# A change to a kernel

A Trainium2 kernel in raw Bass. Each change is traced through the code before it is run; then its result is given, and at the end why.

## The inputs

From the reference program:

~~~python
D_MODEL = 1024
BATCH = 1
SEQ = 256
DEPTH = 1
GRID_W = 64
CTX_LEN = 256
EPS = 1e-6
ROPE_THETA = 10000.0
Q_BLOCK = 128
DIFF_HEADS = 4
DIFF_HEAD_DIM = 64
DIFF_V_DIM = 2 * DIFF_HEAD_DIM
DIFF_WIDTH = DIFF_HEADS * DIFF_V_DIM
DIFF_SCALE = DIFF_HEAD_DIM ** -0.5
MLA_HEADS = 4
MLA_NOPE = 128
MLA_ROPE = 64
MLA_V = 128
MLA_Q_RANK = 256
MLA_KV_RANK = 128
MLA_WIDTH = MLA_HEADS * MLA_V
MLA_SCALE = (MLA_NOPE + MLA_ROPE) ** -0.5
MIX_WIDTH = DIFF_WIDTH + MLA_WIDTH
ROPE_PAIRS = DIFF_HEAD_DIM // 4
IN_SPLITS = (DIFF_HEADS * 2 * DIFF_HEAD_DIM,
             DIFF_HEADS * 2 * DIFF_HEAD_DIM,
             DIFF_HEADS * DIFF_V_DIM,
             MLA_Q_RANK,
             MLA_KV_RANK,
             MLA_ROPE)
IN_COLS = sum(IN_SPLITS)
N_EXPERTS = 32
TOP_K = 4
D_FF = 1024
SWIGLU_LIMIT = 7.0
SWIGLU_ALPHA = 1.702
MOE_BLOCK = 128
PLE_DIM = 256
MIX_WIDTH_2 = D_MODEL
POOL_WIDTH = MIX_WIDTH_2 // 2
POOL_WINDOWS = (2, 4, 8, 16)
N_POOL_GROUPS = len(POOL_WINDOWS)
def setup_inputs(seed=0):
    out = dict(first_inputs(seed))
    for name, value in second_inputs(seed + 1).items():
        if name != "x":
            out[name + "_2"] = value
    return out
def setup_inputs(seed=0):
    import zlib
    import numpy as np
    out = dict(_drawn_inputs(seed))
    spreads = {}
    factors = {'attn_norm_w': 3.856,
     'q_norm_w': 8.0,
     'kv_norm_w': 8.0,
     'lambda_q1': 4.064,
     'lambda_q2': 64.0,
     'lambda_k2': 3.886,
     'subln_w': 12.773,
     'router_b': 26.702,
     'b1': 28.535,
     'b2': 35.641,
     'attn_sinks_2': 5.295,
     'ln1_b_2': 2.892,
     'ln2_b_2': 3.158,
     'b_ple_gate_2': 8.0,
     'ffn_norm_w': 4.26}
    for name, (base, spread) in spreads.items():
        noise = np.random.default_rng([zlib.crc32(name.encode()), seed]).standard_normal(out[name].shape)
        drawn = base * np.exp(spread * noise) if base else spread * noise
        out[name] = __import__('jax').numpy.asarray(drawn.astype(out[name].dtype))
    for name, factor in factors.items():
        out[name] = (out[name] * factor).astype(out[name].dtype)
    return out
~~~

## The kernel

This version passes the check below. Parts that the changes do not touch are left out, as marked.

~~~python
from contextlib import ExitStack
import concourse.bass as bass
from concourse import mybir
F32 = mybir.dt.float32
F32R = mybir.dt.float32r
I32 = mybir.dt.int32
U32 = mybir.dt.uint32
ALU = mybir.AluOpType
ACT = mybir.ActivationFunctionType
AX = mybir.AxisListType.X
P = 128
D = 1024
KD = D // P
T = 256
NT = T // P
EPS = 1e-6
H = 4
DQ, DK, DV, CQ, CKV, KR = 0, 512, 1024, 1536, 1792, 1920
IN_COLS = 1984
Q_RANK, KV_RANK, NOPE, ROPE = 256, 128, 128, 64
# ... lines 21 to 23 left out
KEYS = 2 * T
# ... lines 25 to 31 left out
IN2 = 1280
# ... lines 33 to 35 left out
QH, KVH, HD = 8, 2, 64
SLOPES = [2.0 ** (-8.0 * (h + 1) / QH) for h in range(QH)]
SLOTS = 12
SLOT = 2048
# ... lines 40 to 51 left out
BACK = ([("w_in2", k) for k in range(KD)] + [("w_out2", j) for j in range(4)]
        + [("w_ple", 0)] + [("ff1", 0)] + [c for j in range(13) for c in (("ff1", j + 1), ("ff2", j))]
        + [("ff1", 14), ("gate", 0), ("ff2", 13), ("ff1", 15), ("gate", 1), ("ff2", 14), ("ff2", 15), ("gate", 2), ("gate", 3)])
CHUNK = {c: n for n, c in enumerate(FRONT)}
# ... lines 56 to 68 stand in the diff
for _c, _n in CHUNK.items():
    if _n < N_BEFORE:
        SLOT_OF[_c], USE_OF[_c], AFTER[_c] = _n % SLOTS, _n // SLOTS + 1, _n - SLOTS + 1
# ... lines 72 to 74 left out
        SLOT_OF[_c], USE_OF[_c] = _s, len(range(_s, N_FRONT, SLOTS)) + _m // BACK_SLOTS + 1
# ... lines 76 to 81 left out
FRONT_TILES = (
    ["cT"] + [f"hT{k}" for k in range(KD)] + ["vecT", "ada0", "modT"]
    + [f"proj{t}_{c}" for t in range(2) for c in (1, 2, 3)]
    + ["proj2_3", "proj3_3"] + [f"proj{t}_{c}" for t in (2, 3) for c in (0, 1, 2)]
    + [f"dkT{h}" for h in range(H)] + ["dqT0", "dqT1"] + ["ckvT", "krT", "cqT"]
# ... lines 87 to 101 stand in the diff
    for i in range(n_units + 3):
        for what, u in (("score", i), ("mix", i - 1), ("turn", i - 2), ("value", i - 3)):
# ... lines 104 to 106 left out
for _what, _u in skewed_order(len(UNITS)):
    if _what == "score":
        FRONT_TILES += [f"s{_u}_{c}" for c in range(2 if UNITS[_u][0] == "d" else 1)]
    elif _what != "mix":
        FRONT_TILES.append(f"{'pT' if _what == 'turn' else 'av'}{_u}")
    if _what == "value" and _u == 3:
# ... lines 113 to 124 stand in the diff
    def put(name, bank):
        at[name] = (bank, held[bank])
        held[bank] += 1
    for part in (FRONT_TILES, BACK_TILES):
# ... lines 129 to 141 left out
def build(nc, a, out):
    with ExitStack() as ctx:
        address = {}
        def sb(name, shape, dt=F32):
# ... lines 146 to 151 left out
        def over(name, shape, place, skip=0):
            return nc.alloc_sbuf_tensor_at(name, shape, F32, offset=address[place] + 4 * skip)
        sems, count = {}, {}
        def sem(name):
            if name not in sems:
                sems[name] = ctx.enter_context(nc.semaphore(name))
                count[name] = 0
            return sems[name]
        banks = [ctx.enter_context(nc.psum_tensor(f"bank{i}", [P, 512], F32)) for i in range(8)]
        ring = sb("ring", [P, SLOTS, SLOT])
        ident = sb("ident", [P, P])
        ones = sb("ones", [P, P])
# ... lines 164 to 168 left out
        cT = sb("cT", [P, KD, 32])
        vecT = sb("vecT", [P, 16])
# ... lines 171 to 174 left out
        lam = sb("lam", [P, 8])
        rope_cos = sb("rope_cos", [P, NT, 64])
        rope_sin = sb("rope_sin", [P, NT, 32])
        stat = sb("stat", [P, 64])
        sq = sb("sq", [P, D])
        ropet = sq[:].rearrange("p (a c) -> p a c", a=2)
        dq = sb("dq", [P, NT, 512])
        dk = sb("dk", [P, 4, 512])
        dv = sb("dv", [P, 4, 512])
# ... lines 184 to 187 left out
        dqT = sb("dqT", [P, H, T])
# ... lines 189 to 240 left out
        bands = hT[:, 4:8, :].rearrange("p g (k t) -> p g k t", k=NT)
        w_pool = cq[:].rearrange("p t (g c) -> p (t g) c", g=2)
        p_tok = ckv[:].rearrange("p (t a) c -> p t (a c)", t=NT)
        neg_dist = kr[:, 0:2, :, :].rearrange("p t a c -> p (t a c)")
        sinks = kr[:, 2, 0, 0:QH]
        b_gate = dv[:, 0:2, :].rearrange("p t c -> p (t c)")
        x2 = xc[:, 2:4, :]
        u_tok, q_tok = dk[:, 0:2, :], dk[:, 2:4, :]
        k_tok = dq[:, 0, :].rearrange("p (t h a c) -> p t h a c", t=NT, h=KVH, a=2)
        v_tok = dq[:, 1, 0:2 * KVH * HD].rearrange("p (t c) -> p t c", t=NT)
# ... lines 251 to 257 stand in the diff
        wide = dk[:, 0:2, :]
        pT = sq[:, 512:1024].rearrange("p (k t) -> p k t", k=2)
        ple = xn[:, 0:2, :]
        bn = sb("bn", [P, NT, 2, 6])
        pick = over("pick", [2 * E, P], "csig")
# ... lines 263 to 268 stand in the diff
        in_hi_b = over("in_hi_b", [P, 2, SLOT], "bc")
        in_lo = {k: over(f"in_lo{k}", [P, SLOT], "ring", SLOT_OF["w_in", k] * SLOT) for k in range(SPLIT_FROM, KD)}
        tok_hi = over("tok_hi", [P, KD, KEYS], "xn")
        tok_lo = over("tok_lo", [P, KD, KEYS], "hT")
        x_hi = over("x_hi", [P, KD, T], "xn", 2 * D)
        x_lo = over("x_lo", [P, KD, T], "hT")
# ... lines 275 to 284 left out
        def full(name):
            return sem(f"bank_full{tile_at[name][0]}")
        def drained(name):
            return sem(f"bank_drained{tile_at[name][0]}")
        def use(name):
            return tile_at[name][1]
        def bank(name):
            return banks[tile_at[name][0]]
        def claim(pe, name):
            if use(name):
                pe.wait_ge(drained(name), use(name))
            return bank(name)
        def take(eng, name):
            eng.wait_ge(full(name), use(name) + 1)
            return bank(name)
        def wait_read(eng, name):
            eng.wait_ge(drained(name), use(name) + 1)
        def stepper(eng, link):
            def step(ins, name=None, tile=None, wait=True):
                if tile is not None:
                    s, v = drained(tile), use(tile) + 1
                else:
                    s = sem(name or link)
                    count[name or link] += 1
                    v = count[name or link]
                ins.then_inc(s, 1)
                if wait:
                    eng.wait_ge(s, v)
            return step
        def ring_wait(eng, chunk):
            eng.wait_ge(sem(f"landed{SLOT_OF[chunk]}"), 16 * USE_OF[chunk])
        def slot(chunk):
            return ring[:, SLOT_OF[chunk], :]
        def used_wait(eng, chunk):
            kind, k = chunk
            if kind == "w_ple":
                eng.wait_ge(full("ple1_1"), use("ple1_1") + 1)
            elif kind == "ff1":
                eng.wait_ge(full(f"part{k}"), use(f"part{k}") + 1)
            elif kind == "ff2" and k < 15:
                eng.wait_ge(sem("wide_used"), k + 1)
            elif chunk == ("ff2", 15):
                eng.wait_ge(full("wide1_1"), use("wide1_1") + 1)
# ... lines 328 to 334 stand in the diff
            n = k - SPLIT_FROM
            return in_hi_a[:, n, 0:IN_COLS] if n < SLOTS - KD else in_hi_b[:, n - (SLOTS - KD), 0:IN_COLS]
        def splits_at(j):
            return [SPLIT.index(c) for c in SPLIT_IN_BLOCK[j]]
# ... lines 339 to 368 stand in the diff
                return a["w_ada"][0, k * P:(k + 1) * P, t * SLOT:(t + 1) * SLOT], slice(0, SLOT), None
            if kind == "w_in":
# ... lines 371 to 385 left out
        def load_chunk(sp, chunk):
            src, cols, parts = source(*chunk)
# ... lines 388 to 391 left out
            if b >= BACK_SLOTS:
                used_wait(sp, BACK[b - BACK_SLOTS])
            elif AFTER[chunk] > 0:
                sp.wait_ge(sem("ring_freed"), AFTER[chunk])
            sp.dma_start(dst, src).then_inc(sem(f"landed{SLOT_OF[chunk]}"), 16)
# ... lines 397 to 468 left out
                    pe.wait_ge(sem("bias_split"), 2)
# ... lines 470 to 540 left out
        def dve_pair(dve, n, pair, which):
# ... lines 542 to 574 left out
            for q in range(4):
                t, c = divmod(q, 2)
                dve.wait_ge(moe("mixed", which), n * 4 + (q + 1))
                cols = slice(c * 512, c * 512 + 512)
# ... lines 579 to 599 left out
        def _(pool):
            step = stepper(pool, "pool_link")
            step(pool.memset(ident[:], 0.0))
            step(pool.affine_select(out=ident[:], in_=ident[:], compare_op=ALU.not_equal, fill=1.0, base=0,
                                    pattern=[[-1, P]], channel_multiplier=1), "consts")
# ... lines 605 to 610 stand in the diff
                    pool.dma_start(mrows[i:97 + i:32, t, :], src).then_inc(sem("bada_in" if t else "bada0_in"), 16)
            pool.dma_start(rb[:], a["router_b"]).then_inc(sem("router_in"), 16)
# ... lines 613 to 623 left out
            for at in (0, E):
                pool.dma_start(b1raw[at:at + E, :], a["b1"][0]).then_inc(sem("bias_in"), 16)
                pool.dma_start(b2raw[at:at + E, :], a["b2"][0]).then_inc(sem("bias_in"), 16)
            pool.wait_ge(sem("hf_done"), 2 * NT)
            for dst, name in ((final_w, "final_norm_w"), (ln1g, "ln1_g_2"), (ln1b, "ln1_b_2")):
                src = a[name] if name != "final_norm_w" else a[name].rearrange("(a n) -> a n", a=1)
                pool.dma_start(dst, src.broadcast_to([P, D])).then_inc(sem("norm_in"), 16)
            pool.dma_start(w_pool, a["w_pool_2"][0].rearrange("g c d -> c g d")).then_inc(sem("mix_in"), 16)
            pool.dma_start(p_tok, a["p_2"][0, 0].rearrange("(t p) c -> p t c", p=P)).then_inc(sem("mix_in"), 16)
            pool.dma_start(neg_dist, a["neg_dist"]).then_inc(sem("mix_in"), 16)
# ... lines 634 to 645 stand in the diff
            def load(dst, src, name, inc=16):
                act.dma_start(dst, src).then_inc(sem(name), 16)
# ... lines 648 to 670 left out
            for k in range(SPLIT_FROM, KD):
# ... lines 672 to 674 left out
                step(act.activation(in_hi(k).bitcast(F32R), slot(("w_in", k))[:, 0:IN_COLS], ACT.Copy), "in_rounded",
                     wait=False)
# ... lines 677 to 768 left out
            def preload_sqrt():
                step(act.activation(stat[:, 56:57], stat[:, 4:5], ACT.Sqrt))
# ... lines 771 to 780 left out
            def transposed(name, dst, k, scale=1.0):
                b = take(act, name)
                step(act.activation(dst, b[:].rearrange("p (k t) -> p k t", k=k), ACT.Copy, scale=scale), tile=name)
            def rounded(name, dst, k=2):
                b = take(act, name)
                step(act.activation(dst.bitcast(F32R), b[:].rearrange("p (k t) -> p k t", k=k), ACT.Copy), "tile_rounded",
                     wait=False)
            for t in range(NT):
                for j in range(2):
# ... lines 790 to 836 stand in the diff
                if j >= 2:
                    act.wait_ge(sem("wide_done"), j - 1)
# ... lines 839 to 842 left out
                step(act.activation(wide_hi[:, j % HELD, :].bitcast(F32R), wide[:, j % 2, :], ACT.Copy), "wide_rounded",
                     wait=False)
# ... lines 845 to 856 left out
        def _(dve):
# ... lines 858 to 862 left out
            dve.wait_ge(sem("consts"), 3)
            step(V.tensor_copy(cT[:, :, 0:2], b[:, 0:16].rearrange("p (i k) -> p k i", i=2)), tile="cT")
# ... lines 865 to 871 left out
            step(V.tensor_copy(vecT[:], take(dve, "vecT")[:, 0:16]), tile="vecT")
# ... lines 873 to 1093 left out
            with dve.If(most_dve > CAP):
                with dve.Fori(1, ROUNDS) as r:
                    with dve.If(most_dve > r * CAP):
                        V.tensor_scalar(iota_s, iota_s, float(CAP), None, ALU.add).then_inc(moe("next_round", OVER), 1)
# ... lines 1098 to 1104 left out
            for t in range(NT):
# ... lines 1106 to 1109 left out
                for half in range(2):
                    cols = slice(half * 512, half * 512 + 512)
                    step(V.scalar_tensor_tensor(out=x2[:, t, cols], in0=x2[:, t, cols], scalar=stat[:, 6 + t:7 + t],
                                                in1=final_w[:, cols], op0=ALU.mult, op1=ALU.mult), "x2_done", wait=False)
            def rest_of(name, dst, hi, k=2):
                b = take(dve, name)
                count["rests"] = count.get("rests", 0) + 1
                dve.wait_ge(sem("tile_rounded"), count["rests"])
                step(V.tensor_tensor(dst.bitcast(F32R), b[:].rearrange("p (k t) -> p k t", k=k), hi, ALU.subtract),
                     tile=name)
            for t in range(NT):
# ... lines 1121 to 1174 stand in the diff
                    bk = take(dve, f"{tiles}{t}_{c}")
                    step(V.scalar_tensor_tensor(out=x2[:, t, cols], in0=x2[:, t, cols], scalar=DEEPNORM, in1=bk[:],
# ... lines 1177 to 1181 left out
                for c in range(2):
                    cols = slice(c * 512, c * 512 + 512)
# ... lines 1184 to 1190 left out
            for t in range(NT):
                layer_norm(t, "wo2", 12, 8, ln1g, ln1b, "h1_done")
# ... lines 1193 to 1200 stand in the diff
                dve.wait_ge(sem("wide_rounded"), j + 1)
                step(V.tensor_tensor(wide_lo[j % HELD].bitcast(F32R), wide[:, j % 2, :], wide_hi[:, j % HELD, :],
# ... lines 1203 to 1206 left out
            for t in range(NT):
                layer_norm(t, "wide", 22, 10, ln2g, ln2b, "h2_done")
                for j in range(2):
                    of = (slice(None), slice(4 * j, 4 * j + 4), slice(t * P, (t + 1) * P))
# ... lines 1211 to 1213 left out
            for n in range(5):
                if n < 4:
                    t, c = divmod(n, 2)
                    b = take(dve, f"gate{t}_{c}")
                    step(V.tensor_tensor(gate_z[:, n, :], b[:], b_gate[:, c * 512:(c + 1) * 512], ALU.add), "gate_in",
                         wait=False)
                if n >= 1:
                    t, c = divmod(n - 1, 2)
                    cols = slice(c * 512, c * 512 + 512)
# ... lines 1223 to 1226 left out
        def _(pe):
            def mm(out_, lhsT, rhs, first, last):
                return pe.matmul(out_, lhsT, rhs, start=first, stop=last, skip_group_check=True)
            def mm3(out_, lhsT, rhs, first, last):
                (ah, al), (bh, bl) = lhsT, rhs
                mm(out_, ah, bh, first, False)
                mm(out_, ah, bl, False, False)
                return mm(out_, al, bh, False, last)
            freed = sem("ring_freed")
            pe.wait_ge(sem("consts"), 4)
# ... lines 1237 to 1466 left out
            mm(b[:, 2 * E:3 * E], ones[:], chosen[:, 1, :], False, True).then_inc(full("rank"), 1)
# ... lines 1468 to 1475 left out
            pe.sem_inc(moe("ring_freed", OVER), SLOTS)
# ... lines 1477 to 1487 left out
            pe.sem_inc(sem("moe_used"), 1)
            def turn_one(name, src, ready, t):
                for j in range(2):
                    pe.wait_ge(sem(ready), NT * t + 1 + j)
                    b = claim(pe, f"{name}{t}_{j}")
                    for i in range(4):
                        k = 4 * j + i
                        m = pe.transpose(b[:, i * P:(i + 1) * P], src[:, t, k * P:(k + 1) * P], ident[:])
# ... lines 1496 to 1576 stand in the diff
                for i in range(2):
                    for t in range(NT):
# ... lines 1579 to 1584 stand in the diff
                    for t in range(NT):
                        m = pe.transpose(b[:, k * T + t * P:k * T + (t + 1) * P], p_tok[:, t, k * P:(k + 1) * P], ident[:])
                m.then_inc(full("plT"), 1)
            def pair_product(out_, kind, j, t, n, src):
                w = [v.rearrange("p (k n) -> p k n", k=2) for v in split_weights(pe, (kind, j))]
                for kk in range(2):
                    k = 2 * j + kk
                    m = mm3(out_, [v[:, k, t * P:(t + 1) * P].bitcast(F32R) for v in src],
# ... lines 1593 to 1605 stand in the diff
                    if j == 3:
                        m.then_inc(full(f"wo21_{n}"), 1)
                    elif n == 1:
                        m.then_inc(freed, 1)
            turn_one("h1T", x2, "h1_done", 0)
            ring_wait(pe, ("w_ple", 0))
            wait_read(pe, "plT")
# ... lines 1613 to 1621 left out
            def wide_part(j):
# ... lines 1623 to 1632 left out
                m.then_inc(full(f"part{j}"), 1)
# ... lines 1634 to 1675 left out
    row = np.repeat(np.arange(T // grid_w, dtype=np.float32), grid_w)
# ... lines 1677 to 1682 left out
    neg_dist = np.where((dist >= 0) & (dist < P), -dist, -1e32).astype(np.float32)
# ... lines 1684 to 1709 left out
~~~

## The check

Each version is built for the chip and then run in the instruction-level simulator with its race detector on. The run must end, and the outputs must be finite and agree with the reference within bounds. A version can fail by a data race, a semaphore race, a deadlock, NaN or inf, wrong values, a read of memory that it has not written, or a refusal by the build. The simulator fills memory that was never written with NaN and refuses most reads of bytes that still belong to an earlier tile. The race detector takes semaphore waits and drains, with what follows from them, as order. Queue order serves between TensorE's matmuls and transposes, except in the row-tile case below; on another engine it does not order a compute instruction's write after an earlier compute instruction's read, whatever the distance. It also counts as data races, when nothing orders them, two engines on one PSUM bank and 32-partition quadrant, reads included; two matmuls from different row tiles of one tiling mode into one bank and quadrant; and two Pool instructions in which different Q7 cores both read or both write the same 16 partitions, the cores being counted from each operand's start partition. A wait on an engine's compute instruction covers its earlier compute instructions. Most reads of SBUF or PSUM bytes last written under another tensor's name are refused, padding included.

## Change 1, to the kernel above

~~~diff
--- before.py
+++ after.py
@@ -56,13 +56,20 @@
 CHUNK.update({c: N_FRONT + N_MOE + n for n, c in enumerate(BACK)})
 ROUNDED = 4
 BACK_SLOTS = SLOTS - ROUNDED
+QKV = (512, IN2)
+POOLED = (0, 512)
 SPLIT = [c for c in BACK if c[0] != "w_ple"]
-IN_RING_HI = [c for c in SPLIT if c[0] != "gate"]
+SPLIT[KD:KD] = [("w_in2u", k) for k in range(KD)]
+IN_RING_HI = [c for c in SPLIT if c[0] not in ("gate", "w_in2u")]
 SPLIT_IN_BLOCK = [[c for c in (("ff1", j + 2), ("ff2", j + 1)) if c in SPLIT] for j in range(16)]
 SPLIT_IN_BLOCK[12:] = [[("ff1", 14), ("gate", 0), ("ff2", 13)], [("ff1", 15), ("gate", 1), ("ff2", 14)],
                        [("ff2", 15), ("gate", 2)], [("gate", 3)]]
 HELD = 3
 AHEAD = 3
+SPLIT_BY_POOL = list(range(AHEAD)) + [SPLIT.index(("w_out2", 0)), SPLIT.index(("w_out2", 2))]
+SPLIT_BY_DVE = [n for n in range(len(SPLIT)) if n not in SPLIT_BY_POOL]
+FIRST_OUT2 = SPLIT.index(("w_out2", 0))
+FIRST_FF = FIRST_OUT2 + 4
 N_BEFORE = N_FRONT + N_MOE
 FREED_BY_PAIR = [(n % SLOTS, n) for n in range(N_BEFORE - SLOTS, N_BEFORE) if n % SLOTS < BACK_SLOTS]
 SLOT_OF, USE_OF, AFTER = {}, {}, {}
@@ -87,15 +94,17 @@
     + ["qrope", "qnope0", "qnope1"] + [f"knope{h}" for h in range(H)] + [f"mv{t}" for t in range(4)] + ["qrT"]
 )
 UNITS = [("d", h, t) for h in range(H) for t in range(NT)] + [("m", h, t) for h in range(H) for t in range(NT)]
-def attention_order(n_units):
+def second_order(n_units):
     order = []
-    for i in range(n_units + 2):
-        if i < n_units:
-            order.append(("score", i))
-        if 1 <= i <= n_units:
-            order.append(("turn", i - 1))
-        if i >= 2:
-            order.append(("value", i - 2))
+    for i in range(n_units + 3):
+        steps = [("score", i), ("turn", i - 2), ("value", i - 3)]
+        if i == 1:
+            steps.insert(1, ("pool", 0))
+        if i == 3:
+            steps.insert(1, ("pool_out", 0))
+        if i == 8:
+            steps.append(("half", 0))
+        order += [(what, u) for what, u in steps if 0 <= u < n_units]
     return order
 def skewed_order(n_units):
     order = []
@@ -113,12 +122,13 @@
         FRONT_TILES += ["ada1", "ada2"] + [f"bc{n}" for n in range(8)]
 FRONT_TILES += [f"mixT{j}" for j in range(4)] + [f"wo{t}_{n}" for t in range(NT) for n in range(2)]
 FRONT_TILES += [f"hfT0_{j}" for j in range(4)] + ["logits"] + [f"hfT1_{j}" for j in range(4)] + ["rank"]
-UNITS2 = [(h, b) for h in range(QH // 2) for b in range(NT)]
-BACK_TILES = [f"xT{t}_{j}" for t in range(NT) for j in range(2)] + [f"in{t}_{n}" for t in range(NT) for n in range(3)]
-BACK_TILES += ["kT", "qT0", "qT1", "pd0", "pd1", "py0", "py1"]
-for _what, _u in attention_order(len(UNITS2)):
-    BACK_TILES += {"score": [f"sw{_u}_0", f"sw{_u}_1"], "turn": [f"tw{_u}"], "value": [f"vw{_u}"]}[_what]
-BACK_TILES += ["oT0", "oT1", "plT"] + [f"wo2{t}_{n}" for t in range(NT) for n in range(2)]
+UNITS2 = [(h, b) for h in range(QH // 2) for b in reversed(range(NT))]
+BACK_TILES = [f"xT{t}_{j}" for t in range(NT) for j in range(2)] + [f"in{t}_{n}" for t in range(NT) for n in (1, 2)]
+BACK_TILES += ["in0_0", "in1_0", "kT", "qT0", "qT1"]
+for _what, _u in second_order(len(UNITS2)):
+    BACK_TILES += {"score": [f"sw{_u}"], "turn": [f"tw{_u}"], "value": [f"vw{_u}"], "pool": ["pd0", "pd1"],
+                   "pool_out": ["py0", "py1"], "half": ["oT0"]}[_what]
+BACK_TILES += ["plT"] + [f"wo20_{n}" for n in range(2)] + ["oT1"] + [f"wo21_{n}" for n in range(2)]
 BACK_TILES += [f"ple{t}_{c}" for t in range(NT) for c in range(2)] + [f"h1T{t}_{j}" for t in range(NT) for j in range(2)]
 def place_tiles():
     held, at = [0] * 8, {}
@@ -251,7 +261,9 @@
         pool_dT = xn[:, 0, :].rearrange("p (g t) -> p g t", g=4)
         q2T = xn[:, 1, :].rearrange("p (j t) -> p j t", j=4)
         k2T = sq[:, 0:KVH * T].rearrange("p (h t) -> p h t", h=KVH)
-        prob2 = dv[:, 2:4, :]
+        prob2 = [dv[:, 2, :], dv[:, 3, :], dk[:, 2, :], dk[:, 3, :]]
+        v_behind = dq[:, 1, 2 * KVH * HD:3 * KVH * HD]
+        not_first = lam[:, 6:7]
         prob2T = [dq[:, 0, :], sq[:, 512:1024]]
         soft = psum_sum[:].rearrange("p (u a) c -> p u (a c)", a=2)
         o2 = u_tok
@@ -263,6 +275,9 @@
         b1rows = over("b1rows", [2 * E, 2 * FF], "dv")
         b2rows = over("b2rows", [2 * E, D], "xc")
         w_hi = over("w_hi", [P, ROUNDED, SLOT], "ring", BACK_SLOTS * SLOT)
+        qkv_hi = over("qkv_hi", [P, KD, QKV[1] - QKV[0]], "ring", BACK_SLOTS * SLOT)
+        slopes = over("slopes", [P, QH, P], "dqT")
+        masks = [over("mask0", [P, P + 2], "rope_cos"), over("mask1", [P, 2 * P], "cT")]
         w_lo = over("w_lo", [P, BACK_SLOTS, SLOT], "ring")
         first_spare = N_PROJ % SLOTS
         in_hi_a = over("in_hi_a", [P, SLOTS - KD, SLOT], "ring", first_spare * SLOT)
@@ -328,7 +343,7 @@
             elif chunk == ("w_out2", 3):
                 eng.wait_ge(full("wo21_1"), use("wo21_1") + 1)
             elif chunk == ("w_in2", 7):
-                eng.wait_ge(full("in1_2"), use("in1_2") + 1)
+                eng.wait_ge(full("in1_0"), use("in1_0") + 1)
             else:
                 eng.wait_ge(sem("ring_freed"), CHUNK[chunk] + 1)
         def in_hi(k):
@@ -339,30 +354,34 @@
         def hi_of(n):
             gate_homes = [gate_hi_a[:, 0, :], gate_hi_a[:, 1, :], gate_hi_b[:], gate_hi_c[:]]
             kind, j = SPLIT[n]
+            if kind == "w_in2":
+                return qkv_hi[:, j, :]
+            if kind == "w_in2u":
+                return w_lo[:, SLOT_OF["w_in2", j], IN2:IN2 + POOLED[1]]
             return gate_homes[j] if kind == "gate" else w_hi[:, IN_RING_HI.index(SPLIT[n]) % ROUNDED, :]
-        def width(kind):
-            return IN2 if kind == "w_in2" else SLOT
+        def of_ring(n):
+            kind, j = SPLIT[n]
+            cols = {"w_in2": QKV, "w_in2u": POOLED}.get(kind, (0, SLOT))
+            return ("w_in2", j) if kind == "w_in2u" else (kind, j), slice(*cols)
         def round_weights(act, n):
-            chunk = SPLIT[n]
-            if chunk in IN_RING_HI[ROUNDED:]:
+            chunk, cols = of_ring(n)
+            if SPLIT[n] in IN_RING_HI[KD:]:
                 used_wait(act, IN_RING_HI[IN_RING_HI.index(chunk) - ROUNDED])
             ring_wait(act, chunk)
-            w = width(chunk[0])
-            act.activation(hi_of(n)[:, 0:w].bitcast(F32R), slot(chunk)[:, 0:w], ACT.Copy)\
-                .then_inc(sem("w_rounded"), 1)
-        def rest_of_weights(dve, n):
-            chunk = SPLIT[n]
-            w = width(chunk[0])
-            dve.wait_ge(sem("w_rounded"), n + 1)
-            dve.tensor_tensor(w_lo[:, SLOT_OF[chunk], 0:w].bitcast(F32R), slot(chunk)[:, 0:w],
-                              hi_of(n)[:, 0:w], ALU.subtract).then_inc(sem("w_split_ahead" if n < AHEAD else "w_split"), 1)
-        def split_weights(pe, chunk):
-            n = SPLIT.index(chunk)
-            if n < AHEAD:
-                pe.wait_ge(sem("w_split_ahead"), n + 1)
+            act.activation(hi_of(n).bitcast(F32R), slot(chunk)[:, cols], ACT.Copy).then_inc(sem("w_rounded"), 1)
+        def rest_of_weights(eng, n):
+            chunk, cols = of_ring(n)
+            eng.wait_ge(sem("w_rounded"), n + 1)
+            eng.tensor_tensor(w_lo[:, SLOT_OF[chunk], cols].bitcast(F32R), slot(chunk)[:, cols], hi_of(n), ALU.subtract)\
+                .then_inc(sem("w_split_pool" if n in SPLIT_BY_POOL else "w_split"), 1)
+        def split_weights(pe, part):
+            n = SPLIT.index(part)
+            if n in SPLIT_BY_POOL:
+                pe.wait_ge(sem("w_split_pool"), SPLIT_BY_POOL.index(n) + 1)
             else:
-                pe.wait_ge(sem("w_split"), n + 1 - AHEAD)
-            return (hi_of(n).bitcast(F32R), w_lo[:, SLOT_OF[chunk], :].bitcast(F32R))
+                pe.wait_ge(sem("w_split"), SPLIT_BY_DVE.index(n) + 1)
+            chunk, cols = of_ring(n)
+            return (hi_of(n).bitcast(F32R), w_lo[:, SLOT_OF[chunk], cols].bitcast(F32R))
         def source(kind, k):
             if kind[:3] == "ada":
                 t = int(kind[3])
@@ -605,6 +624,7 @@
             step(pool.memset(ones[:], 1.0), "consts")
             step(pool.memset(cT[:], 0.0), "consts")
             step(pool.memset(mrows[:], 0.0), "consts")
+            step(pool.tensor_scalar(not_first, ident[:, 0:1], -1.0, 1.0, ALU.mult, ALU.add), "consts")
             for t in range(3):
                 for i in range(2):
                     src = a["b_ada"][0, t * SLOT:(t + 1) * SLOT].rearrange("(q n) -> q n", q=4)
@@ -634,12 +654,26 @@
             pool.dma_start(sinks, a["attn_sinks_2"].broadcast_to([P, QH])).then_inc(sem("mix_in"), 16)
             wait_read(pool, "logits")
             pool.dma_start(bands, a["pool_bands"].rearrange("g (k p) t -> p g k t", p=P)).then_inc(sem("mix_in"), 16)
-            for n in range(AHEAD):
+            pool.wait_ge(sem("bias_split"), 2)
+            for h in range(QH):
+                step(pool.tensor_scalar(slopes[:, h, :].bitcast(F32R), ident[:], SLOPES[h], None, ALU.mult), "consts")
+            pool.wait_ge(sem("mix_in"), 80)
+            for blk in range(NT):
+                w = (blk + 1) * P
+                of = slice(1, w) if blk else slice(1, P + 1)
+                ends = masks[blk][:, 0:1] if blk else masks[blk][:, 0:P + 2:P + 1]
+                step(pool.tensor_scalar(ends.bitcast(F32R), ident[:, 0:1] if blk else ident[:, 0:2], 0.0, None, ALU.mult),
+                     "consts")
+                step(pool.tensor_scalar(masks[blk][:, of].bitcast(F32R), neg_dist[:, 1:w] if blk else neg_dist[:, P:2 * P],
+                                        1.0, None, ALU.mult), "consts")
+            for n in SPLIT_BY_POOL[:AHEAD]:
                 rest_of_weights(pool, n)
             pool.wait_ge(sem("moe_used"), 1)
             pool.dma_start(ln2g, a["ln2_g_2"].broadcast_to([P, D])).then_inc(sem("norm2_in"), 16)
             pool.dma_start(ln2b, a["ln2_b_2"].broadcast_to([P, D])).then_inc(sem("norm2_in"), 16)
             pool.dma_start(b_gate, a["b_ple_gate_2"].broadcast_to([P, D])).then_inc(sem("b_gate_in"), 16)
+            for n in SPLIT_BY_POOL[AHEAD:]:
+                rest_of_weights(pool, n)
         @block.scalar
         def _(act):
             step = stepper(act, "act_link")
@@ -790,47 +824,52 @@
                     rounded(f"xT{t}_{j}", x_hi[:, 4 * j:4 * j + 4, t * P:(t + 1) * P], 4)
                 if t == 0:
                     act.wait_ge(moe("ring_freed", MAIN), freed_by(PAIRS - 1, 18 + AHEAD, MAIN))
-            for n in range(AHEAD, 8):
+            for n in range(AHEAD, FIRST_OUT2):
                 round_weights(act, n)
-            for t in range(NT):
-                b = take(act, f"in{t}_0")
-                step(act.activation(u_tok[:, t, :], b[:], ACT.Copy), tile=f"in{t}_0")
+            step(act.activation(stat[:, 57:58], stat[:, 56:57], ACT.Exp))
+            for t in range(NT):
                 b = take(act, f"in{t}_1")
                 step(act.activation(q_tok[:, t, :], b[:], ACT.Copy), tile=f"in{t}_1")
             transposed("kT", k2T, 2)
             transposed("qT0", q2T[:, 0:2, :], 2, HD ** -0.5)
             transposed("qT1", q2T[:, 2:4, :], 2, HD ** -0.5)
-            transposed("pd0", pool_dT[:, 0:2, :], 2)
-            transposed("pd1", pool_dT[:, 2:4, :], 2)
-            for what, u in attention_order(len(UNITS2)):
+            for t in range(NT):
+                b = take(act, f"in{t}_0")
+                step(act.activation(u_tok[:, t, :], b[:], ACT.Copy), tile=f"in{t}_0")
+            for what, u in second_order(len(UNITS2)):
                 h, blk = UNITS2[u]
-                w = (blk + 1) * P
+                w = 2 * P if blk else P + 1
                 if what == "score":
-                    for i in range(2):
-                        act.wait_ge(sem("masked"), u + 1)
-                        step(act.activation(prob2[:, u % 2, i * w:(i + 1) * w], prob2[:, u % 2, i * w:(i + 1) * w], ACT.Exp,
-                                            bias=soft[:, u, 4 + i:5 + i], accum_out=soft[:, u, 8 + i:9 + i]), wait=False)
-                    step(act.activation(soft[:, u, 10:12], soft[:, u, 6:8], ACT.Exp), "exp2_done")
+                    b = take(act, f"sw{u}")
+                    act.wait_ge(sem("max2_done"), u + 1)
+                    if u >= 4:
+                        act.wait_ge(full(f"tw{u - 4}"), use(f"tw{u - 4}") + 1)
+                    step(act.activation(prob2[u % 4][:, 0:w], b[:, 0:w], ACT.Exp, bias=soft[:, u, 4:5],
+                                        accum_out=soft[:, u, 8:9]), "exp2_done", wait=False)
+                    step(act.activation(prob2[u % 4][:, T:T + w], b[:, T:T + w], ACT.Exp, bias=soft[:, u, 5:6],
+                                        accum_out=soft[:, u, 9:10]), tile=f"sw{u}")
                     if u % 2:
-                        round_weights(act, 8 + u // 2)
-                elif what == "turn":
-                    b = take(act, f"tw{u}")
-                    step(act.activation(prob2T[u % 2][:, 0:2 * w], b[:, 0:2 * w], ACT.Copy), tile=f"tw{u}")
-            rounded("oT0", x_hi[:, 4:6, :])
+                        round_weights(act, FIRST_OUT2 + u // 2)
+                elif what == "pool":
+                    transposed("pd0", pool_dT[:, 0:2, :], 2)
+                    transposed("pd1", pool_dT[:, 2:4, :], 2)
+                elif what == "half":
+                    rounded("oT0", x_hi[:, 4:6, :])
+            preload_sqrt()
+            transposed("plT", pT, 2)
             rounded("oT1", x_hi[:, 6:8, :])
-            transposed("plT", pT, 2)
             for t in range(NT):
                 act.wait_ge(sem("ms_done"), 8 + t)
                 step(act.activation(stat[:, 16 + t:17 + t], stat[:, 12 + t:13 + t], ACT.Sqrt), "root_done")
                 for j in range(2):
                     rounded(f"h1T{t}_{j}", x_hi[:, 4 * j:4 * j + 4, t * P:(t + 1) * P], 4)
                 if t == 0:
-                    round_weights(act, 12)
+                    round_weights(act, FIRST_FF)
                     for n in range(4):
                         t_, c = divmod(n, 2)
                         name = f"ple{t_}_{c}"
                         step(act.activation(ple[:, t_, c * 512:(c + 1) * 512], take(act, name)[:], ACT.Copy), tile=name)
-            for n in (13, 14):
+            for n in (FIRST_FF + 1, FIRST_FF + 2):
                 round_weights(act, n)
             for j in range(16):
                 b = take(act, f"part{j}")
@@ -1121,54 +1160,53 @@
                 for j in range(2):
                     of = (slice(None), slice(4 * j, 4 * j + 4), slice(t * P, (t + 1) * P))
                     rest_of(f"xT{t}_{j}", x_lo[of], x_hi[of], 4)
-            for n in range(AHEAD, 8):
+            for n in range(AHEAD, FIRST_OUT2):
                 rest_of_weights(dve, n)
+            dve.wait_ge(sem("consts"), 5)
             for t in range(NT):
                 b = take(dve, f"in{t}_2")
                 for i in range(2):
-                    step(V.tensor_copy(k_tok[:, t, :, i, :], b[:, 0:P].rearrange("p (h c) -> p h c", h=KVH)))
+                    step(V.tensor_copy(k_tok[:, t, :, i, :], b[:, 0:P].rearrange("p (h c) -> p h c", h=KVH)),
+                         "keys_done" if i else None)
+                if t == 0:
+                    step(V.tensor_scalar(v_behind, b[:, P:2 * P], not_first, None, ALU.mult))
                 step(V.tensor_copy(v_tok[:, t, :], b[:, P:2 * P]), tile=f"in{t}_2")
-            dve.wait_ge(sem("mix_in"), 80)
-            for what, u in attention_order(len(UNITS2)):
+            for what, u in second_order(len(UNITS2)):
                 h, blk = UNITS2[u]
-                w = (blk + 1) * P
+                w = 2 * P if blk else P + 1
                 if what == "score":
+                    b = take(dve, f"sw{u}")
+                    step(V.tensor_reduce(soft[:, u, 4:6], b[:].rearrange("p (i k) -> p i k", i=2)[:, :, 0:w], AX, ALU.max,
+                                         negate=True), "max2_done")
+                    if u == 5:
+                        rest_of_weights(dve, FIRST_OUT2 + 1)
+                elif what == "turn":
+                    b = take(dve, f"tw{u}")
                     if u >= 2:
-                        dve.wait_ge(full(f"tw{u - 2}"), use(f"tw{u - 2}") + 1)
-                    for i in range(2):
-                        b = take(dve, f"sw{u}_{i}")
-                        step(V.scalar_tensor_tensor(out=prob2[:, u % 2, i * w:(i + 1) * w], in0=neg_dist[:, 2 * P - w:2 * P],
-                                                    scalar=SLOPES[2 * h + i], in1=b[:, 0:w],
-                                                    op0=ALU.mult, op1=ALU.add), tile=f"sw{u}_{i}")
-                    step(V.tensor_reduce(soft[:, u, 0:2], prob2[:, u % 2, 0:2 * w].rearrange("p (i k) -> p i k", i=2),
-                                         AX, ALU.max))
-                    sink = sinks[:, 2 * h:2 * h + 2]
-                    step(V.tensor_tensor(soft[:, u, 2:4], soft[:, u, 0:2], sink, ALU.max))
-                    step(V.tensor_scalar(soft[:, u, 4:6], soft[:, u, 2:4], -1.0, None, ALU.mult), wait=False)
-                    step(V.tensor_tensor(soft[:, u, 6:8], sink, soft[:, u, 2:4], ALU.subtract), "masked")
-                    if u in (2, 4, 6):
-                        rest_of_weights(dve, 7 + u // 2)
-                    if u == 1:
-                        for j in range(2):
-                            b = take(dve, f"py{j}")
-                            for i in range(2):
-                                g = 2 * j + i
-                                src = b[:, i * T:(i + 1) * T]
-                                step(V.tensor_scalar(x_hi[:, g, :].bitcast(F32R), src, vecT[:, 12 + g:13 + g], None, ALU.mult))
-                                step(V.scalar_tensor_tensor(out=x_lo[:, g, :].bitcast(F32R), in0=src, scalar=vecT[:, 12 + g:13 + g],
-                                                            in1=x_hi[:, g, :], op0=ALU.mult, op1=ALU.subtract),
-                                     tile=f"py{j}" if i else None)
+                        dve.wait_ge(full(f"vw{u - 2}"), use(f"vw{u - 2}") + 1)
+                    step(V.tensor_copy(prob2T[u % 2][:, 0:2 * (blk + 1) * P], b[:, 0:2 * (blk + 1) * P]), tile=f"tw{u}")
+                elif what == "pool_out":
+                    for j in range(2):
+                        b = take(dve, f"py{j}")
+                        for i in range(2):
+                            g = 2 * j + i
+                            src = b[:, i * T:(i + 1) * T]
+                            step(V.tensor_scalar(x_hi[:, g, :].bitcast(F32R), src, vecT[:, 12 + g:13 + g], None, ALU.mult))
+                            step(V.scalar_tensor_tensor(out=x_lo[:, g, :].bitcast(F32R), in0=src, scalar=vecT[:, 12 + g:13 + g],
+                                                        in1=x_hi[:, g, :], op0=ALU.mult, op1=ALU.subtract),
+                                 tile=f"py{j}" if i else None)
                 elif what == "value":
-                    step(V.tensor_tensor(soft[:, u, 12:14], soft[:, u, 8:10], soft[:, u, 10:12], ALU.add))
-                    step(V.reciprocal(soft[:, u, 14:16], soft[:, u, 12:14]))
+                    wait_read(dve, f"sw{u}")
+                    step(V.reciprocal(soft[:, u, 14:16], soft[:, u, 8:10]))
                     b = take(dve, f"vw{u}")
                     step(V.tensor_tensor(o2[:, blk, h * P:(h + 1) * P].rearrange("p (i c) -> p i c", i=2),
                                          b[:, 0:P].rearrange("p (i c) -> p i c", i=2),
                                          soft[:, u, 14:16].unsqueeze(2).broadcast_to([P, 2, HD]), ALU.mult),
                          tile=f"vw{u}")
-            rest_of_weights(dve, 11)
-            for j in range(2):
-                rest_of(f"oT{j}", x_lo[:, 4 + 2 * j:6 + 2 * j, :], x_hi[:, 4 + 2 * j:6 + 2 * j, :])
+                elif what == "half":
+                    rest_of("oT0", x_lo[:, 4:6, :], x_hi[:, 4:6, :])
+            rest_of_weights(dve, FIRST_OUT2 + 3)
+            rest_of("oT1", x_lo[:, 6:8, :], x_hi[:, 6:8, :])
             def layer_norm(t, tiles, at, root, g, b_, done):
                 for c in range(2):
                     cols = slice(c * 512, c * 512 + 512)
@@ -1193,8 +1231,8 @@
                 for j in range(2):
                     of = (slice(None), slice(4 * j, 4 * j + 4), slice(t * P, (t + 1) * P))
                     rest_of(f"h1T{t}_{j}", h_lo[of], x_hi[of], 4)
-                rest_of_weights(dve, 12 + t)
-            rest_of_weights(dve, 14)
+                rest_of_weights(dve, FIRST_FF + t)
+            rest_of_weights(dve, FIRST_FF + 2)
             for j in range(16):
                 wait_read(dve, f"part{j}")
                 step(V.tensor_tensor(wide[:, j % 2, :], wide[:, j % 2, :], wide[:, j % 2, :], ALU.mult), "squared")
@@ -1496,81 +1534,47 @@
                     m.then_inc(full(f"{name}{t}_{j}"), 1)
             for t in range(NT):
                 turn_one("xT", x2, "x2_done", t)
-            parts = [(0, 512), (512, 1024), (1024, 1280)]
-            bi = {(t, n): claim(pe, f"in{t}_{n}") for t in range(NT) for n in range(3)}
+            parts = {1: (0, 512), 2: (512, 768)}
+            bi = {(t, n): claim(pe, f"in{t}_{n}") for t in range(NT) for n in parts}
             for k in range(KD):
                 w = split_weights(pe, ("w_in2", k))
                 for t in range(NT):
                     wait_read(pe, f"xT{t}_{k // 4}")
-                    for n, (lo, hi) in enumerate(parts):
+                    for n, (lo, hi) in parts.items():
                         m = mm3(bi[t, n][:, 0:hi - lo], [v[:, k, t * P:(t + 1) * P].bitcast(F32R) for v in (x_hi, x_lo)],
                                 [v[:, lo:hi] for v in w], k == 0, k == KD - 1)
                         if k == KD - 1:
                             m.then_inc(full(f"in{t}_{n}"), 1)
+            def turn_keys_and_queries():
+                pe.wait_ge(sem("keys_done"), NT)
+                b = claim(pe, "kT")
+                for h in range(KVH):
+                    for t in range(NT):
+                        m = pe.transpose(b[:, h * T + t * P:h * T + (t + 1) * P],
+                                         k_tok[:, t, h].rearrange("p a c -> p (a c)"), ident[:])
+                m.then_inc(full("kT"), 1)
+                wait_read(pe, "in0_1")
+                wait_read(pe, "in1_1")
+                for j in range(2):
+                    b = claim(pe, f"qT{j}")
+                    for i in range(2):
+                        for t in range(NT):
+                            k = 2 * j + i
+                            m = pe.transpose(b[:, i * T + t * P:i * T + (t + 1) * P], q_tok[:, t, k * P:(k + 1) * P], ident[:])
+                    m.then_inc(full(f"qT{j}"), 1)
+            bu = [claim(pe, f"in{t}_0") for t in range(NT)]
+            for k in range(KD):
+                if k == KD // 2:
+                    turn_keys_and_queries()
+                w = split_weights(pe, ("w_in2u", k))
+                for t in range(NT):
+                    m = mm3(bu[t][:], [v[:, k, t * P:(t + 1) * P].bitcast(F32R) for v in (x_hi, x_lo)], w,
+                            k == 0, k == KD - 1)
+                    if k == KD - 1:
+                        m.then_inc(full(f"in{t}_0"), 1)
                 if k < KD - 1:
                     m.then_inc(freed, 1)
-            wait_read(pe, "in1_2")
-            pe.sem_inc(freed, 1)
-            wait_read(pe, "in0_2")
-            b = claim(pe, "kT")
-            for h in range(KVH):
-                for t in range(NT):
-                    m = pe.transpose(b[:, h * T + t * P:h * T + (t + 1) * P],
-                                     k_tok[:, t, h].rearrange("p a c -> p (a c)"), ident[:])
-            m.then_inc(full("kT"), 1)
-            wait_read(pe, "in0_1")
-            wait_read(pe, "in1_1")
-            for j in range(2):
-                b = claim(pe, f"qT{j}")
-                for i in range(2):
-                    for t in range(NT):
-                        k = 2 * j + i
-                        m = pe.transpose(b[:, i * T + t * P:i * T + (t + 1) * P], q_tok[:, t, k * P:(k + 1) * P], ident[:])
-                m.then_inc(full(f"qT{j}"), 1)
-            wait_read(pe, "in0_0")
-            wait_read(pe, "in1_0")
-            pe.wait_ge(sem("mix_in"), 80)
-            for j in range(2):
-                b = claim(pe, f"pd{j}")
-                for i in range(2):
-                    g = 2 * j + i
-                    for t in range(NT):
-                        m = mm(b[:, i * T:(i + 1) * T], u_tok[:, t, g * P:(g + 1) * P], bands[:, g, t, :], t == 0, t == 1)
-                m.then_inc(full(f"pd{j}"), 1)
-            for j in range(2):
-                wait_read(pe, f"pd{j}")
-                b = claim(pe, f"py{j}")
-                for i in range(2):
-                    g = 2 * j + i
-                    m = mm(b[:, i * T:(i + 1) * T], w_pool[:, g, :], pool_dT[:, g, :], True, True)
-                m.then_inc(full(f"py{j}"), 1)
-            wait_read(pe, "kT")
-            wait_read(pe, "qT1")
-            for what, u in attention_order(len(UNITS2)):
-                h, blk = UNITS2[u]
-                w = (blk + 1) * P
-                if what == "score":
-                    for i in range(2):
-                        b = claim(pe, f"sw{u}_{i}")
-                        rows = slice(HD * i, HD * i + HD)
-                        mm(b[:, 0:w], q2T[rows, h, blk * P:(blk + 1) * P], k2T[rows, h // 2, 0:w], True, True)\
-                            .then_inc(full(f"sw{u}_{i}"), 1)
-                elif what == "turn":
-                    pe.wait_ge(sem("exp2_done"), u + 1)
-                    b = claim(pe, f"tw{u}")
-                    for n in range(2 * (blk + 1)):
-                        m = pe.transpose(b[:, n * P:(n + 1) * P], prob2[:, u % 2, n * P:(n + 1) * P], ident[:])
-                    m.then_inc(full(f"tw{u}"), 1)
-                else:
-                    wait_read(pe, f"tw{u}")
-                    b = claim(pe, f"vw{u}")
-                    kv = (h // 2) * HD
-                    for i in range(2):
-                        for n in range(blk + 1):
-                            m = mm(b[:, i * HD:(i + 1) * HD], prob2T[u % 2][:, i * w + n * P:i * w + (n + 1) * P],
-                                   v_tok[:, n, kv:kv + HD], n == 0, n == blk)
-                    m.then_inc(full(f"vw{u}"), 1)
-            for j in range(2):
+            def turn_half(j):
                 for u in range(4 * j, 4 * j + 4):
                     wait_read(pe, f"vw{u}")
                 b = claim(pe, f"oT{j}")
@@ -1579,6 +1583,66 @@
                         k = 2 * j + i
                         m = pe.transpose(b[:, i * T + t * P:i * T + (t + 1) * P], o2[:, t, k * P:(k + 1) * P], ident[:])
                 m.then_inc(full(f"oT{j}"), 1)
+            pe.wait_ge(sem("consts"), 5 + QH + 2 * NT)
+            wait_read(pe, "kT")
+            wait_read(pe, "qT1")
+            for what, u in second_order(len(UNITS2)):
+                h, blk = UNITS2[u]
+                w = 2 * P if blk else P + 1
+                if what == "score":
+                    b = claim(pe, f"sw{u}")
+                    for i in range(2):
+                        at, head = i * T, 2 * h + i
+                        rows = slice(HD * i, HD * i + HD)
+                        mm(b[:, at:at + masks[blk].shape[1]], slopes[:, head, :].bitcast(F32R), masks[blk][:].bitcast(F32R),
+                           True, False)
+                        mm(b[:, at:at + 1], ones[0:1, :], sinks[0:1, head:head + 1], False, False)
+                        m = mm(b[:, at + 1:at + w], q2T[rows, h, blk * P:(blk + 1) * P], k2T[rows, h // 2, blk:blk + w - 1],
+                               False, True)
+                    m.then_inc(full(f"sw{u}"), 1)
+                elif what == "turn":
+                    wait_read(pe, f"sw{u}")
+                    b = claim(pe, f"tw{u}")
+                    for i in range(2):
+                        for n in range(blk + 1):
+                            at = i * T + (n * P if blk else 1)
+                            m = pe.transpose(b[:, (i * (blk + 1) + n) * P:(i * (blk + 1) + n + 1) * P],
+                                             prob2[u % 4][:, at:at + P], ident[:])
+                    m.then_inc(full(f"tw{u}"), 1)
+                elif what == "value":
+                    wait_read(pe, f"tw{u}")
+                    wait_read(pe, "in1_2")
+                    b = claim(pe, f"vw{u}")
+                    kv = (h // 2) * HD
+                    for i in range(2):
+                        for n in range(blk + 1):
+                            at = (i * (blk + 1) + n) * P
+                            v = v_behind[:, kv:kv + HD] if blk and n == 0 else v_tok[:, n, kv:kv + HD]
+                            m = mm(b[:, i * HD:(i + 1) * HD], prob2T[u % 2][:, at:at + P], v, n == 0, n == blk)
+                    m.then_inc(full(f"vw{u}"), 1)
+                elif what == "pool":
+                    wait_read(pe, "in0_0")
+                    wait_read(pe, "in1_0")
+                    pe.sem_inc(freed, 1)
+                    pe.wait_ge(sem("mix_in"), 80)
+                    for j in range(2):
+                        b = claim(pe, f"pd{j}")
+                        for i in range(2):
+                            g = 2 * j + i
+                            for t in range(NT):
+                                m = mm(b[:, i * T:(i + 1) * T], u_tok[:, t, g * P:(g + 1) * P], bands[:, g, t, :],
+                                       t == 0, t == 1)
+                        m.then_inc(full(f"pd{j}"), 1)
+                elif what == "pool_out":
+                    for j in range(2):
+                        wait_read(pe, f"pd{j}")
+                        b = claim(pe, f"py{j}")
+                        for i in range(2):
+                            g = 2 * j + i
+                            m = mm(b[:, i * T:(i + 1) * T], w_pool[:, g, :], pool_dT[:, g, :], True, True)
+                        m.then_inc(full(f"py{j}"), 1)
+                elif what == "half":
+                    turn_half(0)
             def turn_p():
                 b = claim(pe, "plT")
                 for k in range(2):
@@ -1593,13 +1657,16 @@
                             [v[:, kk, n * 512:(n + 1) * 512] for v in w], k == 0, k == KD - 1)
                 return m
             turn_p()
-            bw = {(t, n): claim(pe, f"wo2{t}_{n}") for t in range(NT) for n in range(2)}
+            bw = {(0, n): claim(pe, f"wo20_{n}") for n in range(2)}
             for j in range(4):
+                if j == 1:
+                    turn_half(1)
                 wait_read(pe, ["py0", "py1", "oT0", "oT1"][j])
                 for n in range(2):
                     m = pair_product(bw[0, n][:], "w_out2", j, 0, n, (x_hi, x_lo))
                     if j == 3:
                         m.then_inc(full(f"wo20_{n}"), 1)
+            bw.update({(1, n): claim(pe, f"wo21_{n}") for n in range(2)})
             for n in range(2):
                 for j in range(4):
                     m = pair_product(bw[1, n][:], "w_out2", j, 1, n, (x_hi, x_lo))
~~~

### Trace

**Step 1. The hunks in order.**
- Constants: `SPLIT` gains eight `("w_in2u", k)` at indices 8..15, `w_out2` moves to 16..19, `FIRST_FF` is 20. The rests are shared between Pool and DVE.
- `second_order` replaces `attention_order`; `BACK_TILES` has one `sw{u}` bank per unit and a new order.
- Views: four `prob2` buffers, `v_behind`, `not_first`.
- Overlays: `qkv_hi`, `slopes`, two `masks`.
- `used_wait(("w_in2", 7))` now names `in1_0`.
- Split helpers: column ranges; semaphore `w_split_pool`.
- Pool: `not_first`, slopes, masks, two late rests.
- ACT: exponentials read PSUM; sink terms are gone.
- DVE: max from PSUM, `tw` copies, pool results, half output.
- PE: the projection in two passes, masks and sinks as matmuls, `turn_half`.

**Step 2. Do the high halves fit and survive?** `qkv_hi` has 8 x 768 = 6144 floats, exactly three 2048-float slots (8, 9, 10). `w_in2u` j puts its high half in `w_lo[:, slot, 1280:1792]` of the slot that holds `w_in2` j, past the chunk's 1280 columns. Its low half overwrites columns 0:512 in place, after `w_rounded` reaches n + 1; the first pass touched only 512:1280. The first three rounds are in left-out lines; they reach only slots 8 and the start of 9, where the old ones reached 8, 9 and 10.

**Step 3. When is that memory reused?** `w_out2` 0 is index 8 of `IN_RING_HI`, so its high half lands in `w_hi[0]`, over `qkv_hi` 0 to 2. It first waits on `w_in2` 4, freed in the second pass at k = 4, after every `qkv_hi` matmul. `w_out2` 3 waits on `in1_0` full. The reloads of the slots of `w_in2` 0 to 6 wait for `freed`, now incremented in the second pass. For k = 7 `pe.sem_inc(freed, 1)` follows `wait_read(pe, "in1_0")`, so no matmul increment is pending then. The total stays eight.

**Step 4. The split counts.** `SPLIT_BY_POOL` is [0, 1, 2, 16, 18]. DVE does 3..15, then 17 at u = 5, 19 after the loop, then 20, 21, 22: ascending, so `SPLIT_BY_DVE.index(n) + 1` matches. ACT rounds 16, 17, 18, 19 at u = 1, 3, 5, 7; DVE's 17 needs `w_rounded` 18, given at u = 3. Pool's 16 and 18 follow `moe_used` and wait for `w_rounded` 17 and 19.

**Step 5. Pool's constants.** `consts` goes affine 1, ones 2, `cT` 3, `mrows` 4, `not_first` 5, slopes 13, masks 17. PE waits for 5 + 8 + 4 = 17. `mix_in` 80 is five DMAs of 16. `mask0` is 130 floats over the 128 of `rope_cos`, so 8 bytes run into what follows; if that is `rope_sin`, declared next, its front use is over. Columns 0 and 129 come from the stride-129 slice and 1..128 from `neg_dist`, so every byte read has been written under the mask's name. `mask1` fills 256 floats of `cT`, and `slopes` 1024 of `dqT`. Other overlays of these places are in left-out lines, and any other use of `lam` column 6 would be there too.

**Step 6. Is the score right?** For u = 0 (h 0, blk 1), a diagonal slope times the mask starts columns 0:256, the sink adds to column 0, and q·k for keys 1..255 adds to columns 1:256. Key 0 is at distance at least 128 from every query of block 1, hence masked anyway. For blk 0, w = 129 and keys 0..127 go to columns 1:129. The second head's start clears the bank's written-bits but not its data, as the Trainium skill's PSUM page says, and the first head accumulates no more. Max and sum both include the sink, so dropping the separate sink term is consistent. In blk 1 the sink probability sits in transposed row 0, where `v_behind` is zero; blk 0 transposes from column 1.

**Step 7. Do the two heads race in one bank?** q·k for i = 0 uses rows 0..63 and for i = 1 rows 64..127, now into the same bank; before they had two banks. Different row tiles of one mode are not ordered by the queue. Between them, however, comes the 128-row mask matmul of i = 1, then the one-row sink. The mask matmul is of another tiling mode, and queue order serves from head 0's product to it and from it to head 1's. The order follows through that instruction, unless the detector compares the pair alone. This stays the weakest point.

**Step 8. Buffers of the unit loop.** `prob2[2]` and `prob2[3]` are `q_tok`; ACT writes `prob2[2]` after `sw2` full, behind the qT transposes on PE. At u = 4 ACT waits for `tw0` full before reusing `prob2[0]`. `prob2T[0]` is `k_tok`, already transposed. DVE waits for `vw{u-2}` before refilling. `o2` is `u_tok`; its first write follows `vw0`, later in PE's queue than the pd matmuls. `pT` overlays `prob2T[1]`, but ACT writes it after `plT` full, behind `vw7`.

**Step 9. Two engines on one `sw` bank.** DVE reduces, then ACT waits `max2_done` u + 1. Only ACT's second exp increments the drained semaphore, and PE's turn and DVE's reciprocal both wait on it. The accumulators are read after that wait.

**Step 10. Can the new order deadlock?** ACT rounds 3..15 before reading `in*_1`; those need only landed chunks. PE at k = 4 waits for the keys from DVE and queries from ACT, neither of which needs the second pass. At i = 1 PE waits for `in1_0`, which ACT reads before score 0. At i = 3 `pool_out` needs ACT's pd copies of i = 1; `vw0` needs DVE's turn 0 of i = 2. At i = 8 the half needs `vw0`..`vw3`, read by i = 6. At the end ACT takes `plT` before `oT1`, as PE produces them. Up to `wo21_1`, `BACK_TILES` follows PE's claim order; the placement loop itself is left out.

**Step 11. Rest of the outputs.** The `rests` count follows xT, oT0, oT1, h1T on both engines. `x_hi[:, 4:6]` is rewritten after `oT0`, past the second projection pass. `preload_sqrt` restores the table. The new Exp preload reads `stat[:, 56:57]`, which `preload_sqrt` writes; an earlier call to it would be in left-out lines. F32R operands of the mask matmul are written as F32R with even widths; the odd-width products stay F32.

**Step 12. Forecast.** No certain fault was found. The riskiest new access is the second head's product into the first head's bank, closed by the full-array `mm(b[:, at:at + masks[blk].shape[1]], ...)` between them. Next come `stat` column 56 and `lam` column 6, both resting on unseen lines. A pass is expected; a data race at the shared `sw` bank is the likeliest alternative.

Verdict before the run: it passes the check (chance of passing: 69 in 100).

### Result

The version failed with a data race.

~~~text
PsumBankConflict: PSUM bank conflict (core 0): PE WRITE(bank5) and the earlier PE WRITE(bank5) both use PSUM bank 5, partitions 0-31, and nothing orders them: the earlier instruction is PE instruction #3032 and engine PE is only synchronized with PE instructions through #3005. PSUM collision: two Tensor Engine matmuls from different row tiles (stationary operands at SBUF partitions 0 and 64, tiling mode 64x128) write the same PSUM bank quadrant (partitions 0-127 and 0-127) without ordering. The PE array runs different row tiles of one tiling mode concurrently; on trn2 this is NRT error 1004 (PSUM_COLLISION) at 4 or more fp32 columns per matmul and silently wrong sums at 1-2 columns.
Prior Instruction I-4860 :  PE Matmult out=[dt.float32@bank5_set+1:[[512, 128], [1, 255]]] in=[dt.float32@sq_set+1:[[1024, 64], [1, 255]], dt.float32@xn_set+1152:[[4096, 64], [1, 128]]] start_tensor_calc=False stop_tensor_calc=True tile_size=(64, 128) tile_position=(0, 0) 
Current Instruction I-4863 :  PE Matmult out=[dt.float32@bank5_set+257:[[512, 128], [1, 255]]] in=[dt.float32@sq_set+65537:[[1024, 64], [1, 255]], dt.float32@xn_set+263296:[[4096, 64], [1, 128]]] start_tensor_calc=False stop_tensor_calc=True tile_size=(64, 128) tile_position=(64, 0)  update:S[bank_full5]++1
~~~

## Trying a fix

Step 7 found this pair and set it aside. I-4860 and I-4863 are unit 0's two `q2T` products, tiling mode 64x128, row tiles 0 and 64, both in bank 5. PE is synchronized only through #3005, before #3032, so the mask and sink matmuls between give no order. A completion wait is needed.

~~~diff
--- before.py
+++ after.py
@@ -1598,6 +1598,10 @@
                            True, False)
                         mm(b[:, at:at + 1], ones[0:1, :], sinks[0:1, head:head + 1], False, False)
+                        if i == 1:
+                            pe.wait_ge(sem("head_scored"), u + 1)
                         m = mm(b[:, at + 1:at + w], q2T[rows, h, blk * P:(blk + 1) * P], k2T[rows, h // 2, blk:blk + w - 1],
                                False, True)
+                        if i == 0:
+                            m.then_inc(sem("head_scored"), 1)
                     m.then_inc(full(f"sw{u}"), 1)
                 elif what == "turn":
~~~

Head 0's product now increments `head_scored`, and PE waits for u + 1 before head 1's product. Scores run u = 0..7 in order, one increment each, so the count matches. The increment stands earlier in PE's own queue, so no deadlock arises, and the next one comes after the wait. The shared bank stays. The cost is one more semaphore; the larger risk is a fault later in the new unit loop or in an overlay resting on left-out lines. Chance of passing: 77 in 100.

The patched version passed the check.

The run confirms that a wait between the two products of a unit is enough for the check, and that no further fault stood behind it; the patched version was not run on a chip. The patch cures the fault and keeps one `sw{u}` bank per unit. The printed lines show no second place: both sink matmuls start at partition 0.

## Why change 1 failed

The deciding rule is in the check: queue order serves between TensorE instructions, except across row tiles. Two products from different row tiles of one mode in one bank and quadrant need a semaphore wait or a drain between them, and disjoint columns do not help.

Before the change each head claimed its own bank, `sw{u}_{i}`, which kept the two row halves apart.

The Trainium skill's PSUM page reports errors or wrong sums for such pairs. Whether the mask matmul in between keeps them apart on silicon was not run.

The trace in hindsight. Step 7 went wrong. It found the exact pair, then closed it with "The order follows through that instruction". It assumed that a mask matmul in another tiling mode passes queue order from head 0's product to head 1's. No printed rule gives that: the check excepts row tiles from queue order, with no clause for instructions between them. The step did name the risk, "unless the detector compares the pair alone", and that is what the run bore out.

Step 12 repeats the error: "No certain fault was found", with the mask matmul named as the closing line. The loop makes the pair in every unit, on every schedule.

Step 12's two lesser suspicions, `stat` column 56 and `lam` column 6, are SBUF places. The message reports a conflict on a PSUM bank between two PE writes, so neither caused this result, and the patched version passed with both as they were.

To carry over. When a change merges per-head PSUM tiles into one bank, check which partitions each matmul's stationary operand starts at; products from different row tiles of one tiling mode need different banks or different quadrants, or a semaphore wait or drain between them, and a full-array matmul queued between them did not count as order for this detector.
